# A change to a kernel

A Trainium2 kernel in Tile for eight cores. Each change is traced through the code before it is run; then its result is given, and at the end why.

## The inputs

From the reference program:

~~~python
D_MODEL = 1024
BATCH = 1
SEQ = 512
DEPTH = 2
N_MIXERS = 2
D_FF = 2816
NORM_EPS = 1e-6
CHUNK = 64
HG_DK = 128
HG_HEADS = D_MODEL // HG_DK
HG_DV = D_MODEL // HG_HEADS
HG_IN = 4 * D_MODEL
N_HG_LAYERS = (DEPTH + 1) // 2
GD_QK_HEADS = 8
GD_V_HEADS = 16
GD_DK = 128
GD_DV = 128
GD_KEY = GD_QK_HEADS * GD_DK
GD_VAL = GD_V_HEADS * GD_DV
GD_QKV = 2 * GD_KEY + GD_VAL
GD_CONV = 4
GD_IN = GD_QKV + GD_VAL + 2 * GD_V_HEADS
N_GD_LAYERS = DEPTH // 2
kernel_name = "hgrn2_gdn_macaron_sandwich_trunk"
_drawn_inputs = setup_float32
def setup_float32(seed: int = 0) -> dict:
    key = jax.random.key(0)
    ks = jax.random.split(key, 16)
    def nrm(k, shape, scale):
        return jax.random.normal(k, shape, jnp.float32) * scale
    dt = jnp.exp(jax.random.uniform(ks[13], (N_GD_LAYERS, GD_V_HEADS), jnp.float32,
                                    minval=math.log(1e-3), maxval=math.log(1e-1)))
    return {
        "x": nrm(ks[0], (BATCH, SEQ, D_MODEL), 1.0),
        "norm_gains": 1.0 + nrm(ks[1], (DEPTH, 6, D_MODEL), 0.02),
        "ffn1_w_in": nrm(ks[2], (DEPTH, D_MODEL, 2 * D_FF), D_MODEL ** -0.5),
        "ffn1_w_out": nrm(ks[3], (DEPTH, D_FF, D_MODEL), D_FF ** -0.5),
        "ffn2_w_in": nrm(ks[4], (DEPTH, D_MODEL, 2 * D_FF), D_MODEL ** -0.5),
        "ffn2_w_out": nrm(ks[5], (DEPTH, D_FF, D_MODEL), D_FF ** -0.5),
        "hg_w_in": nrm(ks[6], (N_HG_LAYERS, D_MODEL, HG_IN), D_MODEL ** -0.5),
        "hg_lower_bounds": 1.0 + nrm(ks[7], (N_HG_LAYERS, HG_HEADS * HG_DK), 0.1),
        "hg_norm_gain": 1.0 + nrm(ks[8], (N_HG_LAYERS, HG_DV), 0.02),
        "hg_w_out": nrm(ks[9], (N_HG_LAYERS, HG_HEADS * HG_DV, D_MODEL), D_MODEL ** -0.5),
        "gd_w_in": nrm(ks[10], (N_GD_LAYERS, D_MODEL, GD_IN), D_MODEL ** -0.5),
        "gd_conv_w": nrm(ks[11], (N_GD_LAYERS, GD_CONV, GD_QKV), GD_CONV ** -0.5),
        "gd_a_log": jnp.log(jax.random.uniform(ks[12], (N_GD_LAYERS, GD_V_HEADS), jnp.float32,
                                                minval=1.0, maxval=16.0)),
        "gd_dt_bias": dt + jnp.log(-jnp.expm1(-dt)),
        "gd_norm_gain": 1.0 + nrm(ks[14], (N_GD_LAYERS, GD_DV), 0.02),
        "gd_w_out": nrm(ks[15], (N_GD_LAYERS, GD_VAL, D_MODEL), GD_VAL ** -0.5),
    }
def setup_float32(seed=0):
    import zlib
    import numpy as np
    out = dict(_drawn_inputs(seed))
    spreads = {}
    factors = {}
    for name, (base, spread) in spreads.items():
        noise = np.random.default_rng([zlib.crc32(name.encode()), seed]).standard_normal(out[name].shape)
        drawn = base * np.exp(spread * noise) if base else spread * noise
        out[name] = __import__('jax').numpy.asarray(drawn.astype(out[name].dtype))
    for name, factor in factors.items():
        out[name] = (out[name] * factor).astype(out[name].dtype)
    return out
def setup_inputs():
    return {k: jnp.asarray(v).astype(jnp.bfloat16) for k, v in setup_float32(0).items()}
~~~

## The kernel

This version passes the check below. Parts that the changes do not touch are left out, as marked.

~~~python
import math
import numpy as np
from concourse import mybir
import concourse.bass as bass
AF = mybir.ActivationFunctionType
OP = mybir.AluOpType
BF = mybir.dt.bfloat16
F32 = mybir.dt.float32
# ... lines 9 to 15 stand in the diff
    p = np.arange(128)
    i, j = p[:, None], p[None, :]
    chunk = (i // 64) == (j // 64)
    ident = np.eye(128)
    sel = np.zeros((128, 64))
    for t in range(2):
        for r in range(8):
            for a in range(16):
                sel[r * 16 + a, t * 32 + t * 16 + a] = 1.0
    strict = chunk & (i < j)
    blk = (i // 16) == (j // 16)
    dm = strict & blk
    fm = strict & ~blk
    incl = chunk & (i <= j)
    tb = np.concatenate([ident, sel, np.ones((128, 128)), strict, -1.0 * dm, -1.0 * fm, incl], axis=1)
    group = ((i % 32) == (j % 32)).astype(np.float64)
    neg = np.where(incl, 0.0, -1e30)
    reset = np.broadcast_to((np.arange(256) % 64 != 0).astype(np.float64), (128, 256))
    tf = np.concatenate([group / 1024, group / 256, incl, chunk, neg, reset, ((i % 32) == np.arange(4)[None, :]) * np.array([[-1.0, -1.0, 1.0, 1.0]])], axis=1)
    return tb.astype(np.float32), np.ascontiguousarray(tf.astype(np.float32))
def kernel(tc, ins, outs):
    nc = tc.nc
    V, S, PE, GP = nc.vector, nc.scalar, nc.tensor, nc.gpsimd
    out = outs[0]
    tb_np, tf_np = _tables()
    import contextlib
    with contextlib.ExitStack() as es:
        pool = es.enter_context(tc.sbuf_pool(name="const", bufs=1))
        wp = es.enter_context(tc.sbuf_pool(name="w", bufs=1))
        wk = es.enter_context(tc.sbuf_pool(name="work", bufs=1))
        pm = es.enter_context(tc.psum_pool(name="pm", bufs=1))
        tff = nc.inline_tensor(tf_np, name="tff")
        nb = tb_np.shape[1]
        nf = tf_np.shape[1]
        cb = pool.tile([128, nb], BF, name="cb")
        cf = pool.tile([128, nf], F32, name="cf")
        cbf = nc.inline_tensor(tb_np.astype(mybir.dt.np(BF)), name="cbf")
        nc.sync.dma_start(out=cb[:], in_=cbf[:, :])
        S.dma_start(out=cf[:, 0:128], in_=tff[:, 0:128])
        pid = nc.sync.partition_id()
        apid = S.partition_id()
        ident = cb[:, 0:128]
        sel = [cb[:, 128 + 32 * t:160 + 32 * t] for t in range(2)]
        ones = cb[:, 192:320]
        strict = cb[:, 320:448]
        dmask = cb[:, 448:576]
        fmask = cb[:, 576:704]
        incl = cb[:, 704:832]
        group = cf[:, 0:128]
        group4 = cf[:, 128:256]
        ltri = cf[:, 256:384]
        chunkones = cf[:, 384:512]
        negm = cf[:, 512:640]
        reset = cf[:, 640:896]
# ... lines 70 to 93 left out
        def load(dst, src, key, rate=330e3):
# ... lines 95 to 178 left out
        ss_ = [[pool.tile([128, 8], F32, name=f"ss{h}{i}") for i in range(2)] for h in range(NH)]
# ... lines 180 to 208 left out
        def spawn(h, gen):
            up = running[0]
            up.kids += 1
            return Fiber(gen, 2 * stage[h] + h, up.uid + (-up.kids,))
# ... lines 213 to 245 left out
            return ap.tensor.name.startswith("bank")
# ... lines 247 to 271 left out
        V, S = Wrap(nc.vector, "dve"), Wrap(nc.scalar, "act")
# ... lines 273 to 276 left out
        def tt(dst, a, b, op, pool=True):
# ... lines 278 to 281 left out
        def sqr(dst, src):
            n = dst.free_size()
            return Op([("act", scost(src, n), lambda: RS.activation(dst, src, AF.Square)),
                       ("dve", vcost((src, dst), n), lambda: RV.tensor_tensor(dst, src, src, op=OP.mult))], [src], [dst])
        def scl(dst, src, col):
            n = dst.free_size()
            return Op([("act", scost(src, n, True), lambda: RS.activation(dst, src, AF.Copy, scale=col)),
                       ("dve", vcost((dst, src), n), lambda: RV.tensor_scalar(out=dst, in0=src, scalar1=col, scalar2=None, op0=OP.mult))], [src, col], [dst])
        def mm(dst, lhsT, rhs, start, stop, bulk=False):
            n = max(dst.free_size(), 64) * (4 if lhsT.dtype == F32 else 1)
            return Op([("pe", n / 1950.0, lambda: PE.matmul(dst, lhsT=lhsT, rhs=rhs, start=start, stop=stop, skip_group_check=True))],
                      [lhsT, rhs], [dst], bulk)
        def mmq(dst, pairs, start, stop, bulk=False):
# ... lines 295 to 317 left out
        def get(cls, spare=0, h=None):
            def free_():
                younger = h is not None and any(f is not None and not f.done and f.rank < me[h].rank for f in me)
                return len(stock[cls]) > spare + younger
            yield from wait(free_)
            return stock[cls].pop(0)
        def put(cls, *ts):
            stock[cls].extend(ts)
        def per(shape, dt, name):
            return [wk.tile(shape, dt, name=f"{name}_{h}", tag=f"{name}_{h}") for h in range(NH)]
        hT_, send_, recv_ = per([128, 8, 256], BF, "hT"), per([128, 2048], BF, "send"), per([128, 2048], BF, "recv")
        hf_, hs_, hb_, dg_ = per([128, 768], BF, "hf"), per([128, 4, 2, 32], BF, "hs"), per([128, 256], BF, "hb"), per([128, 128], BF, "dg")
        xc_, Ebc_ = per([128, 4, 259], BF, "xc"), per([128, 4, 128], F32, "Ebc")
        qk_ = per([128, 2, 2, 128], BF, "qk")
        oR_ = per([128, 8, 64], BF, "oR")
        sb_ = [[wk.tile([128, 128], BF, name=f"sb{e}{i}", tag=f"sb{e}{i}") for i in range(3)] for e in range(2)]
        sf_ = [[wk.tile([128, 128], F32, name=f"sf{e}{i}", tag=f"sf{e}{i}") for i in range(3)] for e in range(2)]
        passed = set()
        stage = [0] * NH
        me = [None] * NH
        ms = [None] * NH
        def sigm(dst, src):
            yield S.activation(dst, src, AF.Exp, scale=-1.0)
            yield S.activation(dst, dst, AF.Ln, scale=2.0 ** -64, bias=c64[0:dst.shape[0]])
            yield S.activation(dst, dst, AF.Exp, scale=-1.0, bias=ln64[0:dst.shape[0]])
        def sumsq(src):
            ss = yield from get("st")
            junk = yield from get("f1")
            yield S.activation(junk[:], src, AF.Square, accum_out=ss[:, 0:1])
            put("f1", junk)
            return ss
        def rstd(ss, grp, eps):
            pg = yield from get("bank")
            yield mm(pg[:, 0:1], grp, ss[:, 0:1], True, True)
            yield S.activation(ss[:, 1:2], pg[:, 0:1], AF.Ln, bias=eps[:])
            put("bank", pg)
            yield S.activation(ss[:, 1:2], ss[:, 1:2], AF.Exp, scale=-0.5)
            return ss[:, 1:2]
        def gather_x(h, rs, hb, gi):
            dg, hs, hT = dg_[h], hs_[h], hT_[h]
            yield V.tensor_scalar(out=dg[:], in0=ident, scalar1=rs, scalar2=None, op0=OP.mult)
            pt = yield from get("bank")
            for c in range(2):
                yield mm(pt[:, c * 128:(c + 1) * 128], hb[:, c * 128:(c + 1) * 128], dg[:], True, True)
            yield V.tensor_tensor(hs[:], pt[:, 0:256].rearrange("p (c q x) -> p q c x", c=2, q=4),
                                  gcol[:, gi].rearrange("p (q c) -> p q c", c=2).unsqueeze(3).to_broadcast([128, 4, 2, 32]), op=OP.mult)
            put("bank", pt)
            TLOG.append((hT.name if hasattr(hT,"name") else "hT", h, round(free["pe"], 2)))
            yield exch(hT[:], hs[:].rearrange("p q c x -> p (q c x)"), "R p f -> S p R f", True, h)
            hold[h] = False
        def post(h, m, gi, half, gnext):
            x, ss = xf[h], ss_[h][stage[h] % 2]
            junk, tmp = (yield from get("f1")), (yield from get("f1"))
            grp, eps = (group4, eps4) if half == 0.5 else (group, eps1)
            yield S.activation(junk[:], m[:, 0:256], AF.Square, accum_out=ss[:, 0:1])
            yield V.tensor_tensor(tmp[:], m[:, 0:256], gains[:, gi // 2], op=OP.mult)
            put("bank", m)
            pg = yield from get("bank")
            yield mm(pg[:, 0:1], grp, ss[:, 0:1], True, True)
# ... lines 377 to 391 stand in the diff
                hold[h] = False
                dst = out[0].rearrange("(h r x) (q j) -> h x q r j", h=NH, r=8, q=4)[h].rearrange("x q r j -> (x q) r j")
                for r, (key, eng) in ((0, ("sp", nc.sync)), (4, ("act", nc.scalar) if h == NH - 1 else ("sp", nc.sync))):
                    op = Op([("out", 0.8, lambda: eng.dma_start(out=dst[:, r:r + 4], in_=ro[:, r:r + 4]))], [ro[:]], [])
                    op.lag = 1.6
# ... lines 397 to 405 stand in the diff
            yield S.activation(q, q, AF.Exp, scale=-0.5)
            put("f1", junk, junk2, tmp)
            spawn(h, power(h, (stage[h] + 1) % 2))
            yield from gather_x(h, q, hb_[h], gnext)
        def power(h, i):
            junk = yield from get("f1")
            yield S.activation(junk[:], xf[h][:], AF.Square, scale=1.0 + 2.0 ** -21, accum_out=ss_[h][i][:, 4:5])
            put("f1", junk)
        def kview(hT, k):
            return hT[:].rearrange("p r (k t a) -> p k t r a", k=8, t=2)[:, k]
        def tview(ap):
            return ap.rearrange("p (t r a) -> p t r a", t=2, r=8)
        def nview(hT, k):
            return hT[:].rearrange("p r (k x) -> p k r x", k=8)[:, k]
        def nat(ap):
            return ap.rearrange("p (r x) -> p r x", r=8)
        def ffn(h, hT, wi, wo, key):
            require(key + "i")
            hf, send, recv = hf_[h][:].rearrange("p (k n) -> p k n", k=3), send_[h], recv_[h]
# ... lines 425 to 442 stand in the diff
            def up(f, dst, s, p):
# ... lines 444 to 451 stand in the diff
                r = 96 if k == 2 else 128
                return mm(pos[t, ch][:], hf[0:r, k, t * 128:(t + 1) * 128], wo[0:r, k, ch * 512:(ch + 1) * 512], k == 0, k == 2, bulk=True)
            def evac(t, ch):
# ... lines 455 to 468 stand in the diff
                hold[h] = True
                for ch in range(2):
                    if t:
                        pos[t, ch] = yield from get("bank")
                    for k in range(0 if t else 2, 3):
                        yield wout(t, ch, k)
                    ev.append(spawn(h, evac(t, ch)))
            yield from join(*ev)
            yield exch(recv[:], send[:], "R (S a) f -> S (R a) f", False, h)
            hold[h] = False
            ps = yield from get("bank")
            for t in range(2):
                i = yield mmq(ps[:, 0:256], [(sel[t], recv[:, t * 1024 + cq * 256:t * 1024 + cq * 256 + 256]) for cq in range(4)], t == 0, t == 1)
            ms[h] = ps
        def outproj(h, oR, w, nk):
            require("hgo" if nk == 8 else "gdo")
            ps = yield from get("bank")
            for k in range(nk):
                i = yield mmq(ps[:, 0:256], [(oR(k), w[k // 8][:, k % 8, cq * 256:cq * 256 + 256]) for cq in range(4)], k == 0, k == nk - 1)
            ms[h] = ps
        hg_S = [None]
        def hgrn(h, hT, wi, wo):
            require("hgi")
            r1 = send_[h][:].bitcast(F32).rearrange("p (i n) -> p i n", i=4)
            r2 = recv_[h][:].rearrange("p (i n) -> p i n", i=8)
            b, EI, sg = r1[:, 0], r1[:, 1], r1[:, 2]
            kk = r2[:, 0:2]
            vt = r2[:, 2].rearrange("p (t c) -> p t c", t=2)
            kt = r2[:, 3].rearrange("p (t c) -> p t c", t=2)
            At = r2[:, 4].rearrange("p (t c) -> p t c", t=2)
            qI, qE = r2[:, 5], r2[:, 6]
            fl = "p n c -> p (n c)"
            def proj(dst, g):
                for k in range(8):
                    i = yield mm(nat(dst), wi[:, k, g], nview(hT, k), k == 0, k == 7, bulk=True)
            def decay(pf):
                af = yield from get("f1")
                lf = yield from get("f1")
                yield S.activation(af[:], pf[:, 0:256], AF.Abs)
                yield S.activation(af[:], af[:], AF.Exp, scale=-1.0)
                yield S.activation(af[:], af[:], AF.Ln, bias=1.0)
                yield V.scalar_tensor_tensor(lf[:], pf[:, 0:256], 0.0, af[:], op0=OP.min, op1=OP.subtract)
                yield V.tensor_tensor_scan(b, reset, lf[:], initial=0.0, op0=OP.mult, op1=OP.add)
                c_ = lf
                yield V.scalar_tensor_tensor(c_[:], pf[:, 0:256], 0.0, af[:], op0=OP.max, op1=OP.add)
                put("bank", pf)
                put("f1", af)
                yield tt(c_[:], c_[:], b, OP.add)
                b4 = b.rearrange("p (n c) -> p n c", c=64)
                c4 = c_[:].rearrange("p (n c) -> p n c", c=64)
                bmid = b4[:, :, 32:33].to_broadcast([128, 4, 64])
                blast = b4[:, :, 63:64].to_broadcast([128, 4, 64])
                dk = yield from get("F")
                d4 = dk[:].rearrange("p (i n c) -> p i n c", i=2, c=64)
# ... lines 523 to 534 left out
            def values(pv):
# ... lines 536 to 538 left out
                yield from turn(vf[:], vt)
# ... lines 540 to 546 left out
            def swish(dst, src, bnk):
                yield from sigm(dst, src)
                yield V.tensor_tensor(dst, dst, src, op=OP.mult)
                put("bank", bnk)
            if h == 0:
                spawn(h, mixer_setup())
            pf = yield from get("bank")
            yield from proj(pf[:, 0:256], 1)
            box = []
            fd = spawn(h, decay_(pf, box))
            pq = yield from get("bank")
            yield from proj(pq[:, 0:256], 0)
            sq = yield from get("f1")
            fq = spawn(h, swish(sq[:], pq[:, 0:256], pq))
            pv = yield from get("bank")
            yield from proj(pv[:, 0:256], 2)
            fv = spawn(h, values(pv))
            def gate():
                pgt = yield from get("bank", 2)
                yield from proj(pgt[:, 0:256], 3)
                yield from swish(sg, pgt[:, 0:256], pgt)
            fg = spawn(h, gate())
            yield from join(fd, fq)
            E1 = box[0]
            yield tt(qI, sq[:], E1[:], OP.mult)
            put("f1", E1)
            fk = spawn(h, turn(kk[:, 0], kt))
# ... lines 574 to 576 left out
            yield tt(qE, sq[:], EI, OP.mult)
            put("f1", sq)
            yield V.scalar_tensor_tensor(At[:], psc[:, 0:256].rearrange("p (t c) -> p t c", t=2), 3e38, incl.unsqueeze(1).to_broadcast([128, 2, 128]), op0=OP.min, op1=OP.mult)
            put("bank", psc)
            yield from join(fk, fv)
            yield from wait(lambda: h == 0 or ("hg", h - 1) in passed)
            pkv = [(yield from get("bank")), (yield from get("bank"))]
            for t in range(2):
                for j in range(2):
                    yield mm(pkv[j][:, t * 128:(t + 1) * 128], kt[64 * j:64 * j + 64, t], vt[64 * j:64 * j + 64, t], True, True)
            po = yield from get("bank")
            for t in range(2):
                yield mm(po[:, t * 128:(t + 1) * 128], vt[:, t], At[:, t], t == 0, False)
            for n in range(4):
                t, j = n // 2, n % 2
                first = (h == 0 and n == 0)
                if not first:
                    Sf, Sb = hg_S[0]
                    yield mm(po[:, n * 64:(n + 1) * 64], Sb[:], qE[:, n * 64:(n + 1) * 64], False, n == 3)
# ... lines 596 to 601 left out
                else:
                    dcol = EI[:, n * 64 + 63:n * 64 + 64]
                    yield V.scalar_tensor_tensor(nSf[:], Sf[:], dcol, src, op0=OP.mult, op1=OP.add)
                yield cp(nSb[:], nSf[:])
                hg_S[0] = (nSf, nSb)
            passed.add(("hg", h))
# ... lines 608 to 610 left out
            yield S.activation(osq[:], po[:, 0:256], AF.Square)
            yield from join(fg)
            yield V.scalar_tensor_tensor(sg, po[:, 0:256], hgain[:, 0:1], sg, op0=OP.mult, op1=OP.mult)
            put("bank", po)
# ... lines 615 to 622 left out
            yield V.tensor_tensor(og[:], sg, rl[:], op=OP.mult)
# ... lines 624 to 628 left out
            if h == 0:
                spawn(h, diag_setup())
# ... lines 631 to 633 left out
        def gdn(h, hT, wi, wo):
# ... lines 635 to 644 left out
            vt = r2[:, 2].rearrange("p (t e) c -> p t e c", t=2)
            ktok = r3[:, 0:256].rearrange("p (t c) -> p t c", t=2)
            W2 = u4(r3[:, 256:768])
            col, fg2, ready = {}, [], set()
            names = ("y", "sp", "g", "Gc", "Gs", "kgs", "neg_eg")
            def proj(dst, c0):
                for k in range(8):
                    i = yield mm(nat(dst), wi[:, k, c0:c0 + 128], nview(hT, k), k == 0, k == 7, bulk=True)
            def gates(pba):
# ... lines 654 to 665 left out
                yield V.tensor_tensor(y[:], p[:, 0:8], dtb[:].rearrange("p t i -> p (t i)"), op=OP.add)
                put("bank", p)
                yield V.scalar_tensor_tensor(sp[:], y[:], -1.0, y[:], op0=OP.mult, op1=OP.min)
                yield S.activation(sp[:], sp[:], AF.Exp)
                yield S.activation(sp[:], sp[:], AF.Ln, bias=1.0)
                yield V.scalar_tensor_tensor(sp[:], y[:], 0.0, sp[:], op0=OP.max, op1=OP.add)
                yield V.tensor_tensor(two(g), four(sp)[:, :, 2:4], nega[:].unsqueeze(1).to_broadcast([128, 2, 2]), op=OP.mult)
# ... lines 673 to 680 left out
                yield V.scalar_tensor_tensor(two(Gs), two(Gc), -1.0, four(sp)[:, :, 0:2], op0=OP.mult, op1=OP.subtract)
                yield S.activation(fl(Ebc[:]), pb[:], AF.Exp)
                fg2.append(spawn(h, gates2()))
# ... lines 684 to 688 left out
            def gates2():
                Gc, Gs, kgs, neg_eg = (col[nm] for nm in names[3:])
                yield V.tensor_tensor(kgs[:, 0:4], Gc[:, 4:8], Gs[:, 0:4], op=OP.add)
                yield S.activation(kgs[:, 0:4], kgs[:, 0:4], AF.Exp)
                yield S.activation(neg_eg[:, 0:4], Gc[:, 0:4], AF.Exp)
                yield V.tensor_scalar(out=neg_eg[:, 0:4], in0=neg_eg[:, 0:4], scalar1=-1.0, scalar2=None, op0=OP.mult)
            def qk(i, src, bnk):
                yield from edge(i, 1)
                yield cp(xc[:, i, 3:259], src)
                passed.add(("x", i, h))
                if bnk is not None:
                    put("bank", bnk)
                p = yield from get("bank", 0, h)
                for j in range(4):
                    yield mm(p[:, 0:256], diag[:, i, j], xc[:, i, j:j + 256], j == 0, j == 3)
                s = yield from get("f1")
                yield from sigm(s[:], p[:, 0:256])
                yield V.tensor_tensor(s[:], s[:], p[:, 0:256], op=OP.mult)
                put("bank", p)
                sb = yield from get("s5")
                yield sqr(sb[:], s[:])
                p = yield from get("bank", 0, h)
                yield mm(p[:, 0:256], ones, sb[:], True, True)
                put("s5", sb)
                rl = yield from get("f1")
                yield S.activation(rl[:], p[:, 0:256], AF.Ln, bias=eps1[:])
                put("bank", p)
                yield S.activation(rl[:], rl[:], AF.Exp, scale=-0.5)
                yield V.scalar_tensor_tensor((qT, kT)[i].rearrange("p t c -> p (t c)"), s[:], (128 ** -0.5, 1.0)[i], rl[:], op0=OP.mult, op1=OP.mult)
                put("f1", s, rl)
            def vals(p):
                yield from edge(2, 2)
                for i in range(2):
                    yield cp(xc[:, 2 + i, 3:259], p[:, i * 256:(i + 1) * 256])
                passed.add(("x", 2, h))
                put("bank", p)
                p = yield from get("bank", 1, h)
                for t in range(2):
                    for i in range(2):
                        for j in range(4):
                            yield mm(p[:, (t * 2 + i) * 128:(t * 2 + i + 1) * 128], xc[:, 2 + i, j + t * 128:j + t * 128 + 128], diag[:, 2 + i, j], j == 0, j == 3)
                s = yield from get("F")
                yield from sigm(s[:], p[:])
                yield V.tensor_tensor(vt.rearrange("p t h v -> p (t h v)"), s[:], p[:], op=OP.mult)
                put("F", s)
                put("bank", p)
            def zgate(p):
                s = yield from get("F")
                yield from sigm(s[:], p[:])
                yield V.tensor_tensor(zs, s[:], p[:], op=OP.mult)
                put("F", s)
                put("bank", p)
            pba = yield from get("bank", 0, h)
            for r in range(2):
                i = yield mmq(pba[:, 0:256], [(wba[:, 4 * r + c], nview(hT, 4 * r + c)) for c in range(4)], r == 0, r == 1)
            fg = spawn(h, gates(pba))
            def edge(lo, n):
                if h:
                    yield from wait(lambda: ("x", lo, h - 1) in passed)
# ... lines 748 to 756 stand in the diff
                yield from proj(p[:, 256:512], 384)
                yield from vals(p)
            def gate():
                yield from join(fv)
                p = yield from get("bank", 1, h)
                yield from proj(p[:, 0:256], 512)
                yield from proj(p[:, 256:512], 640)
                yield from zgate(p)
            fv = spawn(h, values())
            fz = spawn(h, gate())
            yield from join(fk, fg)
            p = yield from get("bank", 0, h)
            for t in range(2):
                yield mm(p[:, t * 128:(t + 1) * 128], kT[:, t], kT[:, t], True, True)
            Lm, Dm = (yield from get("h1")), (yield from get("h1"))
            B = yield from get("B")
            for t in range(2):
                yield V.tensor_tensor(Lm[:, 2 * t:2 * t + 2], Gam[:, 2 * t:2 * t + 2], b3(p[:, t * 128:(t + 1) * 128], 2), op=OP.mult)
            put("bank", p)
            yield tt(Dm[:], Lm[:], b3(dmask), OP.mult)
            def side(Lm):
                p = yield from get("bank", 0, h)
                for t in range(2):
                    yield mm(p[:, t * 128:(t + 1) * 128], kT[:, t], ident, True, True)
                yield cp(fl(ktok), p[:, 0:256])
                put("bank", p)
                fw = spawn(h, weigh())
                yield from join(fq)
                p = yield from get("bank", 0, h)
                for t in range(2):
                    yield mm(p[:, t * 128:(t + 1) * 128], kT[:, t], qT[:, t], True, True)
                for t in range(2):
                    yield V.tensor_tensor(B[:, 2 * t:2 * t + 2, 128:256], Gam[:, 2 * t:2 * t + 2], b3(p[:, t * 128:(t + 1) * 128], 2), op=OP.mult)
                put("bank", p)
                yield tt(qTe.rearrange("p (t e) c -> p t e c", t=2), Ebc.rearrange("p (t e) c -> p t e c", t=2), qT.unsqueeze(2).to_broadcast([128, 2, 2, 128]), OP.mult)
                yield from join(fw)
            def prep():
                yield tt(Fm, Lm[:], b3(fmask), OP.mult)
                put("h1", Lm)
            def weigh():
                yield from join(fg2[0])
                by = lambda c: c[:, 0:4].rearrange("p (t e) -> p t e", t=2).unsqueeze(3).to_broadcast([128, 2, 2, 128])
                kt4 = ktok.unsqueeze(2).to_broadcast([128, 2, 2, 128])
                yield tt(B[:, :, 0:128].rearrange("p (t e) c -> p t e c", t=2), kt4, by(col["kgs"]), OP.mult)
                ready.add("B")
                yield tt(ek.rearrange("p (t e) c -> p t e c", t=2), kt4, by(col["neg_eg"]), OP.mult)
            fp = spawn(h, prep())
            fs = spawn(h, side(Lm))
            def mm4(lhs, rhs, add=None):
                p = yield from get("bank", 0, h)
                for u in range(4):
                    yield mm(p[:, u * 128:(u + 1) * 128], lhs[:, u], rhs[:, u], True, True)
                o = yield from get("h1")
                if add is None:
                    yield cp(fl(o[:]), p[:])
                else:
                    yield V.tensor_tensor(fl(o[:]), p[:], fl(add[:]), op=OP.add)
# ... lines 814 to 817 left out
            def both(*gens):
                boxes = [[] for _ in gens]
                fs_ = [spawn(h, task(b_, g_)) for b_, g_ in zip(boxes, gens)]
# ... lines 821 to 828 left out
            def plus1(o, a):
                yield tt(o[:], a[:], b3(ident), OP.add)
            fV = spawn(h, plus1(V1, Dt))
            D2, D2t = yield from both(mm4(Dt, Dm), mm4(Dm, Dt))
            yield from join(fV)
            put("h1", Dm, Dt)
            D4, D4t, V2 = yield from both(mm4(D2t, D2), mm4(D2, D2t), mm4(D2, V1, V1))
            put("h1", D2, D2t, V1)
            D8, V3 = yield from both(mm4(D4t, D4), mm4(D4, V2, V2))
            put("h1", D4, D4t, V2)
            (Rt,) = yield from both(mm4(D8, V3, V3))
            put("h1", D8, V3)
            def apply(lhs, rhs):
                pbs = [(yield from get("bank", 0, h)), (yield from get("bank", 0, h))]
                for u in range(4):
                    yield mm(pbs[u // 2][:, (u % 2) * 256:(u % 2) * 256 + 256], lhs[:, u], rhs[:, u], True, True)
                o = yield from get("B")
                for i in range(2):
                    yield cp(fl(o[:, 2 * i:2 * i + 2]), pbs[i][:])
                    put("bank", pbs[i])
                return o
            def first_apply():
                yield from join(fs)
                b1[0] = yield from apply(Rt, B)
                put("B", B)
                put("h1", Rt)
            b1 = [None]
            yield from join(fp)
            fb = spawn(h, first_apply())
            X, Xt = yield from both(mm4(Rt, Fm), mm4(Fm, Rt))
            IX, IXt = (yield from get("h1")), (yield from get("h1"))
            fi = spawn(h, plus1(IX, X)), spawn(h, plus1(IXt, Xt))
            (X2t,) = yield from both(mm4(X, Xt))
            yield from join(*fi)
            put("h1", X, Xt)
            p = yield from get("bank", 0, h)
            for u in range(4):
                yield mm(p[:, u * 128:(u + 1) * 128], ident, IXt[:, u], True, False)
                yield mm(p[:, u * 128:(u + 1) * 128], IX[:, u], X2t[:, u], False, True)
            Q = yield from get("h1")
            yield cp(fl(Q[:]), p[:])
            put("bank", p)
            put("h1", IX, IXt, X2t)
            yield from join(fb)
            B3 = yield from apply(Q, b1[0])
            put("B", b1[0])
            put("h1", Q)
            for j in range(2):
                p = yield from get("bank", 0, h)
                for u in range(4):
                    yield mm(p[:, u * 128:(u + 1) * 128], ek[64 * j:64 * j + 64, u], B3[64 * j:64 * j + 64, u, 0:128], True, True)
                yield cp(fl(Mt[:, j]), p[:])
                put("bank", p)
            p = yield from get("bank", 0, h)
            for u in range(4):
                yield mm(p[:, u * 128:(u + 1) * 128], ek[:, u], B3[:, u, 128:256], True, True)
            yield V.tensor_tensor(fl(W2), p[:], fl(qTe), op=OP.add)
            put("bank", p)
# ... lines 887 to 898 stand in the diff
                    t, j = n // 2, n % 2
# ... lines 900 to 911 stand in the diff
                        continue
                    nSb, nSf = sb_[e][(4 * h + n) % 3], sf_[e][(4 * h + n) % 3]
                    if first:
                        yield V.tensor_copy(nSf[:], sl)
                    else:
                        dcol = Ebc[:, u, j * 64 + 63:j * 64 + 64]
                        yield V.scalar_tensor_tensor(nSf[:], Sf[:], dcol, sl, op0=OP.mult, op1=OP.add)
                    yield cp(nSb[:], nSf[:])
                    gd_S[e] = (nSb, nSf)
            ogt, zg = (yield from get("h1")), (yield from get("F"))
            og = fl(ogt[:]).rearrange("p (s e x) -> p s e x", s=8, e=2)
            zp = zs.rearrange("p (e t c) -> p e t c", e=2, t=2)
            z4 = zg[:].rearrange("p (t e c) -> p t e c", t=2, e=2)
# ... lines 925 to 937 stand in the diff
                yield S.activation(rl[:], rl[:], AF.Exp, scale=-0.5)
                yield V.tensor_tensor(og[:, 4 * t:4 * t + 4].rearrange("p s e x -> p e s x"), z4[:, t].rearrange("p e (s x) -> p e s x", s=4),
                                      rl[:].rearrange("p (e s x) -> p e s x", e=2, s=4), op=OP.mult)
                put("f1", rl)
            ff = [spawn(h, finish(t)) for t in range(2)]
            yield from join(*[spawn(h, scan(e)) for e in range(2)])
            passed.add(("gd", h))
# ... lines 945 to 951 stand in the diff
            oR = oR_[h]
            yield exch(oR[:], og.rearrange("p s e x -> p s (e x)"), "R p S f -> S p R f", False, h)
            hold[h] = False
            put("h1", ogt)
            yield from outproj(h, lambda k: oR[:, k // 2, (k % 2) * 32:(k % 2) * 32 + 32], wo, 16)
        subs = []
        for l in range(2):
            subs.append((l * 6 + 0, 0.5, "ffn", (l, 0)))
            subs.append((l * 6 + 2, 1.0, "hg" if l == 0 else "gd", None))
            subs.append((l * 6 + 4, 0.5, "ffn", (l, 1)))
        def warmup(n):
            p = yield from get("bank")
            for i in range(n):
                yield mm(p[:], ident, cb[:, 192:704], True, True)
            put("bank", p)
        def first_columns():
            p = yield from get("bank")
            yield mm(p[:, 0:96], gr[:], ident[0:96, 0:96], True, True)
            yield V.tensor_copy(gcol[:].rearrange("p i k -> p (i k)"), p[:, 0:96])
            put("bank", p)
        def mixer_setup():
            yield V.tensor_copy(negb[:], negm)
            yield V.tensor_copy(dtb[:, :, 2:4], ab[:, 1].unsqueeze(1).to_broadcast([128, 2, 2]))
            p = yield from get("bank")
            yield mm(p[:, 0:32], rows[:], ident[0:32, 0:32], True, True)
            yield V.tensor_copy(cols[:], p[:, 0:32])
            put("bank", p)
            yield S.activation(nega[:], ab[:, 0], AF.Exp)
            yield V.tensor_scalar(out=nega[:], in0=nega[:], scalar1=-1.0, scalar2=None, op0=OP.mult)
        def diag_setup():
            for i in range(4):
                for j in range(4):
                    yield scl(diag[:, i, j], ident, cols[:, 4 * i + j:4 * i + j + 1])
        def half_net(h):
            if h == 0:
                spawn(h, warmup(6))
                spawn(h, first_columns())
            ss = yield from sumsq(xb[:, h])
            yield cp(xf[h][:], xb[:, h])
            spawn(h, power(h, 0))
            rs = yield from rstd(ss, group, eps1)
            yield from gather_x(h, rs, xb[:, h], 0)
            put("st", ss)
            if h == 0:
                spawn(h, warmup(5))
            for si, (gi, half, kind, key) in enumerate(subs):
                stage[h] = si
                me[h].rank = 2 * si + h
                if kind == "ffn":
                    yield from ffn(h, hT_[h], *w_f[key], f"f{key[0] * 2 + key[1]}")
                elif kind == "hg":
                    yield from hgrn(h, hT_[h], *w_hg)
                else:
                    yield from gdn(h, hT_[h], *w_gd)
# ... lines 1006 to 1061 left out
        with tc.manual_schedule(engines={ET.PE, ET.Activation, ET.DVE, ET.SP}):
            print("END", play(BIAS))
            print("MODEL", TLOG)
~~~

## The check

Each version is built for the chip and then run in the instruction-level simulator with its race detector on. The run must end, and the outputs must be finite and agree with the reference within bounds. A version can fail by a data race, a semaphore race, a deadlock, NaN or inf, wrong values, a read of memory that it has not written, or a refusal by the build. The simulator fills memory that was never written with NaN and refuses most reads of bytes that still belong to an earlier tile. Tile gives a tile its slot at its first write; tiles of one tag take their slots in the order in which the code first writes them, while other ready work may be reordered; a deadlock over slots is found when the kernel is built.

## Change 1, to the kernel above

~~~diff
--- before.py
+++ after.py
@@ -9,7 +9,7 @@
 G8 = [list(range(8))]
 NH = 2
 EPS = 1e-6
-BIAS = {(1, -5, 0): 0.15, (0, -15, 0): 0.2, (0, -13, 0): 0.75, (0, 29): -0.15, (0, -43, 1): -0.5, (1, -32, 0): -0.45, (0, -63, 0): -0.1, (0, 18): -0.1, (0, -44, 0): -0.5, (1, -29, 0): 0.4, (1, -40, 0): -0.5, (0, -5, 0): -0.1, (0, -9, 0): 0.15, (0, 12): -0.5, (1, -69, 0): 0.55, (1, -16, 0): -0.2, (1, -48, 0): -0.4, (1, -19, 0): -0.35, (1, -2, 0): 0.05, (0, -30, 0): 0.3, (0, 8): -0.1, (1, -47, 0): -0.5, (0, 14): -0.4, (0, -39, 0): 0.4, (0, -61, 0): -0.1, (0, -20, 0): 0.15, (0, -32, 0): 0.4, (0, -35, 0): 0.75, (1, 12): -0.35, (1, 13): -0.15, (0, -74, 0): -0.1, (0, -34, 0): 0.35, (1, 6): -0.1, (1, -17, 0): -0.4, (1, -26, 0): 0.35, (0, 6): -0.2, (0, -73, 0): 0.4, (0, -68, 0): 0.5, (1, -63, 0): 1.45, (1, -31, 0): 0.4, (1, -62, 0): 0.45, (1, -52, 0): 0.15, (0, -66, 0): 0.6, (1, -8, 0): -0.1, (1, 7): 0.55, (1, 8): -0.5, (1, -56, 0): 0.35, (1, -14, 0): 0.2, (1, 31): 0.15, (0, -23, 0): 0.3, (0, 21): 0.1, (1, -28, 0): -0.15, (1, -55, 0): 0.4, (1, -6, 0): 0.15, (1, -4, 0): -0.35, (0, 31): 0.1, (0, -50, 0): 0.25, (1, -36, 0): -0.1, (0, -48, 0): -0.5, (0, 25): -0.1, (1, 25): 0.15, (1, -25, 0): 0.7, (0, -49, 0): -0.15, (1, -10, 0): 0.25, (1, -21, 0): 0.25, (1, -51, 0): 0.05, (1, -60, 0): -0.1, (0, -29, 0): -0.5, (0, -28, 0): -0.35, (0, 7): -0.1, (0, -16, 0): 0.05, (1, -23, 0): 0.55, (1, -20, 0): 0.65, (1, -39, 0): -0.1, (1, -66, 0): -0.3, (0, -11, 0): 0.4, (1, 32): -0.2, (1, -30, 0): 0.1, (1, -46, 0): 0.1, (0, -24, 0): -0.1, (0, -20, 1): -0.25, (0, -45, 0): 0.1, (1, 24): 0.3, (0, -37, 0): -0.05, (0, -57, 0): 0.1, (1, -33, 0): 0.3, (1, -1, 0): 0.35, (0, -1, 0): -0.3, (0, 2): -0.15, (0, 27): 0.15, (1, 15): 0.1, (0, -17, 0): 0.15, (1, -27, 0): 0.4, (0, -41, 0): -0.1, (1, 0): 0.6, (0, 24): -0.15, (0, 26): 0.15, (1, -58, 0): 0.05, (0, -43, 0): -0.2, (0, -46, -1, 0): 0.1, (0, 10): -0.15, (0, -47, 0): 0.55, (1, -59, 0): -0.25, (1, -57, 0): 0.1, (1, -42, 0): 0.3, (0, 11): -0.2, (1, -38, 0): -0.2, (1, -39, 1): 0.3, (1, -41, -1, 0): 0.3, (1, 18): -0.4, (0, -59, 0): 0.5, (0, -18, 0): 0.15, (0, 13): 0.05, (1, -41, 0): 0.3, (0, -70, 0): 0.3, (0, -7, 0): -0.3, (1, 9): -0.5, (1, -65, 0): 0.45, (1, -61, 0): 1.15, (0, -25, 0): 0.65, (0, -38, 0): 0.6, (0, -36, 0): 0.45, (0, -71, 0): -0.4, (0, 28): 0.3, (0, -67, 0): 0.4, (1, -50, 0): 0.1, (1, -15, 0): -0.4, (0, -62, 0): -0.3, (0, -33, 0): 0.3, (1, -24, 0): 0.55, (0, 32): -0.35, (1, 19): -0.1, (0, 16): -0.4, (0, 15): -0.1, (0, -60, 0): 0.1, (1, -38, 2): -0.3, (0, 20): 0.2, (0, -27, 0): -0.5, (1, -35, -1, 0): 0.2, (1, -34, 0): -0.1, (0, -26, 0): -0.15, (1, 28): -0.2, (1, -43, 0): -0.1, (0, -54, 0): -0.2, (0, -31, 0): 0.3}
+BIAS = {}
 def input_shard_spec():
     return {}
 def _tables():
@@ -377,15 +377,16 @@
             rs = ss[:, 1:2]
             hold[h] = True
             if gnext is not None:
+                pq = yield from get("bank")
                 junk2 = yield from get("f1")
                 yield V.scalar_tensor_tensor(junk2[:], x[:], 2.0, tmp[:], op0=OP.mult, op1=OP.mult, accum_out=ss[:, 3:4])
                 yield S.activation(junk[:], tmp[:], AF.Square, accum_out=ss[:, 2:3])
             yield S.activation(rs, pg[:, 0:1], AF.Ln, bias=eps[:])
             if gnext is not None:
-                yield mm(pg[:, 8:11], group, ss[:, 2:5], True, True)
+                yield mm(pq[:, 0:3], group, ss[:, 2:5], True, True)
+            put("bank", pg)
             yield S.activation(rs, rs, AF.Exp, scale=-0.5)
             if gnext is None:
-                put("bank", pg)
                 xo, ro = hb_[h], hT_[h]
                 yield V.scalar_tensor_tensor(xo[:], tmp[:], rs, xf[h][:], op0=OP.mult, op1=OP.add)
                 yield exch(ro[:], xo[:], "R (q x) f -> S (x q) R f", True, h, sizes=dict(q=4))
@@ -397,9 +398,9 @@
                     yield op
                 return
             q = ss[:, 5:6]
-            yield V.tensor_scalar(out=q, in0=pg[:, 8:9], scalar1=rs, scalar2=pg[:, 9:10], op0=OP.mult, op1=OP.add)
-            yield V.tensor_scalar(out=q, in0=q, scalar1=rs, scalar2=pg[:, 10:11], op0=OP.mult, op1=OP.add)
-            put("bank", pg)
+            yield V.tensor_scalar(out=q, in0=pq[:, 0:1], scalar1=rs, scalar2=pq[:, 1:2], op0=OP.mult, op1=OP.add)
+            yield V.tensor_scalar(out=q, in0=q, scalar1=rs, scalar2=pq[:, 2:3], op0=OP.mult, op1=OP.add)
+            put("bank", pq)
             yield V.scalar_tensor_tensor(x[:], tmp[:], rs, x[:], op0=OP.mult, op1=OP.add)
             yield S.activation(q, q, AF.Ln, bias=eps1[:])
             yield cp(hb_[h][:], x[:])
@@ -425,18 +426,19 @@
             def proj(dst, g, c0, n):
                 for k in range(8):
                     i = yield mm(tview(dst), wi[:, k, g, c0:c0 + n], kview(hT, k), k == 0, k == 7, bulk=True)
-            def act(s, p, q):
+            def act(s, p, bank):
                 yield from sigm(s, p)
                 yield V.tensor_tensor(s, s, p, op=OP.mult)
+                put("bank", bank)
             pg01 = yield from get("bank", 1)
             yield from proj(pg01[:, 0:256], 0, 0, 128)
             yield from proj(pg01[:, 256:512], 0, 128, 128)
             s01 = yield from get("F")
-            a01 = spawn(h, act(s01[:], pg01[:], 0))
-            pgu2 = yield from get("bank", 1)
-            yield from proj(pgu2[0:96, 0:256], 0, 256, 96)
+            a01 = spawn(h, act(s01[:], pg01[:], pg01))
+            pg2 = yield from get("bank", 1)
+            yield from proj(pg2[0:96, 0:256], 0, 256, 96)
             s2 = yield from get("f1")
-            a2 = spawn(h, act(s2[0:96], pgu2[0:96, 0:256], 0))
+            a2 = spawn(h, act(s2[0:96], pg2[0:96, 0:256], pg2))
             pu01 = yield from get("bank", 1)
             yield from proj(pu01[:, 0:256], 1, 0, 128)
             yield from proj(pu01[:, 256:512], 1, 128, 128)
@@ -444,8 +446,9 @@
                 yield from join(f)
                 yield V.tensor_tensor(dst, s, p, op=OP.mult)
             u01 = spawn(h, up(a01, hf[:, 0:2].rearrange("p k n -> p (k n)"), s01[:], pu01[:]))
-            yield from proj(pgu2[0:96, 256:512], 1, 256, 96)
-            u2 = spawn(h, up(a2, hf[0:96, 2], s2[0:96], pgu2[0:96, 256:512]))
+            pu2 = yield from get("bank", 1)
+            yield from proj(pu2[0:96, 0:256], 1, 256, 96)
+            u2 = spawn(h, up(a2, hf[0:96, 2], s2[0:96], pu2[0:96, 0:256]))
             require(key + "o")
             pos = {}
             def wout(t, ch, k):
@@ -455,14 +458,14 @@
                 yield cp(send[:, t * 1024 + ch * 512:t * 1024 + (ch + 1) * 512], pos[t, ch][:])
                 put("bank", pos[t, ch])
             yield from join(u01)
-            put("bank", pg01, pu01)
+            put("bank", pu01)
             put("F", s01)
             for ch in range(2):
                 pos[0, ch] = yield from get("bank")
                 for k in range(2):
                     yield wout(0, ch, k)
             yield from join(u2)
-            put("bank", pgu2)
+            put("bank", pu2)
             put("f1", s2)
             ev = []
             for t in range(2):
@@ -748,9 +751,10 @@
                     yield V.tensor_copy(xc[:, lo:lo + n, 0:3], xc_[h - 1][:, lo:lo + n, 256:259])
             p = yield from get("bank", 0, h)
             yield from proj(p[:, 0:256], 128)
-            fk = spawn(h, qk(1, p[:, 0:256], None))
-            yield from proj(p[:, 256:512], 0)
-            fq = spawn(h, qk(0, p[:, 256:512], p))
+            fk = spawn(h, qk(1, p[:, 0:256], p))
+            p = yield from get("bank", 0, h)
+            yield from proj(p[:, 0:256], 0)
+            fq = spawn(h, qk(0, p[:, 0:256], p))
             def values():
                 p = yield from get("bank", 1, h)
                 yield from proj(p[:, 0:256], 256)
@@ -887,12 +891,13 @@
             yield from join(fv)
             yield from wait(lambda: h == 0 or ("gd", h - 1) in passed)
             pS = [(yield from get("bank", 0, h)), (yield from get("bank", 0, h))]
-            po = yield from get("bank", 0, h)
-            for j in range(2):
-                for u in range(4):
-                    yield mm(pS[j][:, u * 128:(u + 1) * 128], B3[64 * j:64 * j + 64, u, 0:128], vt[64 * j:64 * j + 64, u // 2, u % 2], u == 0, False)
+            po = [(yield from get("bank", 0, h)), (yield from get("bank", 0, h))]
+            for e in range(2):
+                for n in range(4):
+                    t, j = n // 2, n % 2
+                    yield mm(pS[e][:, n * 128:(n + 1) * 128], B3[64 * j:64 * j + 64, 2 * t + e, 0:128], vt[64 * j:64 * j + 64, t, e], n == 0, False)
             for u in range(4):
-                yield mm(po[:, u * 128:(u + 1) * 128], vt[:, u // 2, u % 2], B3[:, u, 128:256], u == 0, False)
+                yield mm(po[u // 2][:, (u % 2) * 128:(u % 2) * 128 + 128], vt[:, u // 2, u % 2], B3[:, u, 128:256], u % 2 == 0, False)
             put("B", B3)
             def scan(e):
                 for n in range(4):
@@ -900,12 +905,12 @@
                     u = t * 2 + e
                     first = (h == 0 and n == 0)
                     last = (h == NH - 1 and n == 3)
-                    sl = pS[j][:, u * 128:(u + 1) * 128]
+                    sl = pS[e][:, n * 128:(n + 1) * 128]
                     if not first:
                         Sb, Sf = gd_S[e]
                         if not last:
                             yield mm(sl, Mt[:, j, u], Sb[:], False, True)
-                        yield mm(po[:, u * 128 + j * 64:u * 128 + j * 64 + 64], Sb[:], W2[:, u, j * 64:j * 64 + 64], False, True)
+                        yield mm(po[t][:, e * 128 + j * 64:e * 128 + j * 64 + 64], Sb[:], W2[:, u, j * 64:j * 64 + 64], False, True)
                     if j == 1:
                         passed.add(("po", h, t, e))
                     if last:
@@ -925,13 +930,14 @@
             def finish(t):
                 yield from wait(lambda: all(("po", h, t, e) in passed for e in range(2)))
                 osq = yield from get("s5")
-                o = po[:, t * 256:(t + 1) * 256]
+                o = po[t][:, 0:256]
                 yield S.activation(osq[:], o, AF.Square)
                 p = yield from get("bank", 0, h)
                 yield mm(p[:, 0:256], ones, osq[:], True, True)
                 put("s5", osq)
                 yield from join(fz)
                 yield V.scalar_tensor_tensor(z4[:, t], o.rearrange("p (e c) -> p e c", e=2), hgain[:, 1:2], zp[:, :, t], op0=OP.mult, op1=OP.mult)
+                put("bank", po[t])
                 rl = yield from get("f1")
                 yield S.activation(rl[:], p[:, 0:256], AF.Ln, scale=1.0 / 128, bias=eps1[:])
                 put("bank", p)
@@ -945,7 +951,6 @@
             put("bank", *pS)
             hold[h] = True
             yield from join(*ff)
-            put("bank", po)
             put("F", zg)
             for nm in names:
                 put("st", col[nm])
~~~

### Trace

1. The hunks, in the diff's order.
 - `BIAS = {}`: the table passed to `play(BIAS)` is emptied; the order and lane choice of scheduled operations change.
 - `post`: a second bank `pq` takes the three-column product formerly at `pg[:, 8:11]`; `pg` is returned earlier.
 - `ffn` first part: `act` takes a bank and returns it; `pgu2` splits into `pg2` and `pu2`.
 - `ffn` second part: `u2` uses `pu2[0:96, 0:256]`, and the later `put` calls follow.
 - `gdn` projections: `qk(1, ...)` and `qk(0, ...)` get one bank each.
 - `gdn` state products: `pS` is indexed by `e` with column block `n`, formerly by `j` with column block `u`; `po` becomes two banks.
 - `scan`: `sl` and the `po` slice are re-indexed.
 - `finish`: it reads `po[t][:, 0:256]` and returns `po[t]` itself; the later `put("bank", po)` is gone.

2. `BIAS`. Does an empty table drop a dependence? The key tuples only go into `play`, whose body is left out. Fibers still use `join`, `wait` and `get` in the printed code. No buffer or index is tied to a key in the printed lines. Nothing wrong shows here, though the order of issue across fibers will differ.

3. `post`. With `gnext` set, `pq` is taken, then `ss[:, 3:4]` is written by VectorE and `ss[:, 2:3]` by ScalarE. `ss[:, 4:5]` comes from the earlier `power` fiber. Then `mm(pq[:, 0:3], group, ss[:, 2:5], True, True)` writes three columns on 128 partitions. The two `tensor_scalar` reads take `pq` columns 0, 1 and 2, the old 8, 9 and 10. Each has one tensor input from PSUM, and pointer scalars do not count against that limit. `pg` is returned after `S.activation(rs, pg[:, 0:1], AF.Ln, bias=eps[:])`, its last reader. With `gnext` None, `pq` is never named, since that branch returns. The names and values agree.

4. Can `post` starve while it holds `pg` and asks for `pq`? `m` goes back by `put("bank", m)` before `pg` is taken, so the fiber holds two at most. Other holders must all be waiting too for a cycle. The size of `stock["bank"]` is in left-out lines, so no total can be formed; no closed cycle follows from the printed lines.

5. `ffn`. `a01 = spawn(h, act(s01[:], pg01[:], pg01))` reads `pg01` in `sigm` and in the multiply, then does `put("bank", bank)`. No later line reads `pg01`: `up` uses `s01` and `pu01`. `a2` does the same with `pg2[0:96, 0:256]`. `pu2` is written by eight matmuls, k = 0 with start and k = 7 with stop, over 96 partitions and 256 columns. `up(a2, ...)` reads exactly those. `put("bank", pu2)` follows `join(u2)`, and `put("bank", pu01)` follows `join(u01)`. Each bank is returned once. The act fibers need no further bank, so a wait for `pu2` is fed by their `put`. This hunk closes.

6. `gdn` projections. Is the rebinding of `p` dangerous? `qk(1, p[:, 0:256], p)` binds its arguments at the call, before `p = yield from get("bank", 0, h)`. Each `qk` copies `src` into `xc` and then returns `bnk`, which is not None in both. The old shared bank had been returned by the second user only; now each returns its own. This closes.

7. `po`. For u = 0, 1, 2, 3 the target is `po[0]` columns 0 and 128, then `po[1]` columns 0 and 128. Start is true at u = 0 and 2, the first matmul in each bank, so the bank's bits are cleared once and the second block overwrites. The operands `vt[:, u // 2, u % 2]` and `B3[:, u, 128:256]` span 128 rows, so one row position serves. `scan` adds at `e * 128 + j * 64` in `po[t]`; with u = 2t + e this is the old location. For e = 1, n = 3 that is `po[1][:, 192:256]`. `finish(t)` waits until both `("po", h, t, e)` are in `passed`, set after n = 2t + 1. The last read of `po[t]` is the `scalar_tensor_tensor` into `z4[:, t]`, before `put("bank", po[t])`. This is sound.

8. `pS` by value. For e = 0: n = 0 gives t = 0, j = 0, block 0:128 with start; n = 1 gives t = 0, j = 1, block 128:256; n = 2 gives t = 1, j = 0, block 256:384; n = 3 gives t = 1, j = 1, block 384:512. Only n = 0 has start, so the other blocks find clear bits and overwrite. `scan` reads `pS[e][:, n * 128:(n + 1) * 128]`, and u = 2t + e matches `2 * t + e`. The four blocks fill 512 fp32 columns, one bank. Arithmetic and flags agree, if the writes land.

9. `pS` by row position. Which array rows do these matmuls use? The operands are `B3[64 * j:64 * j + 64, 2 * t + e, 0:128]` and `vt[64 * j:64 * j + 64, t, e]`, K = 64. So j = 0 starts at partition 0 and j = 1 at partition 64: row tiles (0, 0) and (64, 0). Each output spans 128 partitions, so all four quadrants of the bank. In the old loop `pS[j]` gave each row tile its own bank. In the new loop the bank `pS[0]` receives row tiles 0, 64, 0, 64 in turn, and `pS[1]` the same.

10. Does anything order the n = 0 and n = 1 matmuls? The Trainium skill's page on PSUM says that different row tiles cannot access the same bank at the same time, that software must synchronise them, and that two such TensorE writes into one bank and quadrant raise `PSUM_COLLISION`. Its TensorE page says that matmuls in distinct row groups run concurrently, starting about 4 ns apart. FIFO order of start and end does not keep their writes apart. Both are issued by one fiber, back to back unless another fiber's matmul falls between, and neither reads the other's output. Tile gives two TensorE instructions on one bank only queue order, which does not suffice across row tiles. No semaphore or wait stands between the two `yield mm` calls.

11. Do other places mix row tiles in a bank? In `hgrn`, `pkv[j]` keeps one bank per j. The `Mt` loop takes a fresh `p` for each j. Later `mm(sl, Mt[:, j, u], Sb[:], False, True)` uses all 128 rows. So the conflict arises only in the re-indexed `pS` loop.

12. Does holding four banks (`pS`, `po`) hang? `finish` needs one more each and the second half waits for `("gd", h - 1)` before taking its own four. Transient holders return theirs. With the pool size unprinted, no cycle is established; this ranks below step 10.

13. Weighing: steps 3 and 5 to 8 keep values, names and flags right. Step 10 is met on both halves with three row-tile alternations per bank and nothing between them to order the writes. The forecast is a PSUM bank conflict between matmuls of different row tiles in `pS[e]`, reported as a race.

Verdict before the run: it fails with a data race (chance of passing: 16 in 100).

### Result

The version failed with a data race.

~~~text
concourse.bass_interp.WorkerRaceCondition: Worker process crashed during simulation: 1 (exit code 1), 2 (exit code 1), 3 (exit code 1), 4 (exit code 1), 5 (exit code 1), 6 (exit code 1), 7 (exit code 1), 8 (exit code 1)
Worker 1 raised bass_rust.PsumBankConflict: PSUM bank conflict (core 0): PE WRITE(bank1_171) and the earlier PE WRITE(bank1_171) both use PSUM bank 1, partitions 0-31, and nothing orders them: the earlier instruction is PE instruction #1812 and engine PE is only synchronized with PE instructions through #1776. PSUM collision: two Tensor Engine matmuls from different row tiles (stationary operands at SBUF partitions 0 and 64, tiling mode 64x128) write the same PSUM bank quadrant (partitions 0-127 and 0-127) without ordering. The PE array runs different row tiles of one tiling mode concurrently; [cut]
Prior Instruction I-1749 :  PE Matmult out=[dt.float32@bank1_171_set:[[512, 128], [1, 128]]] in=[dt.bfloat16@recv_0_255_set+1024:[[2048, 64], [1, 128]], dt.bfloat16@B2_218_set:[[1024, 64], [1, 128]]] start_tensor_calc=True stop_tensor_calc=False tile_size=(64, 128) tile_position=(0, 0) ldweights=False  layer=timed_kernel
Current Instruction I-1750 :  PE Matmult out=[dt.float32@bank1_171_set+128:[[512, 128], [1, 128]]] in=[dt.bfloat16@recv_0_255_set+132096:[[2048, 64], [1, 128]], dt.bfloat16@B2_218_set+65536:[[1024, 64], [1, 128]]] start_tensor_calc=False stop_tensor_calc=False tile_size=(64, 128) tile_position=(64, 0) ldweights=False  layer=timed_kernel
Prior Instruction Traceback:
File "kernel.py", line 1068, in kernel
print("END", play(BIAS))
File "kernel.py", line 1059, in play
instr = fn()
File "kernel.py", line 292, in <lambda>
return Op([("pe", n / 1950.0, lambda: PE.matmul(dst, lhsT=lhsT, rhs=rhs, start=start, stop=stop, skip_group_ch
~~~

## Trying a fix

Step 10 found this fault: I-1749 and I-1750 are n = 0 and n = 1 for one e, at tile_position (0, 0) and (64, 0), both writing bank1_171, the second at column 128. Indexing pS by j gives each row tile its own bank; the split po can stay.

~~~diff
--- before.py
+++ after.py
@@ -893,8 +893,7 @@
             pS = [(yield from get("bank", 0, h)), (yield from get("bank", 0, h))]
             po = [(yield from get("bank", 0, h)), (yield from get("bank", 0, h))]
-            for e in range(2):
-                for n in range(4):
-                    t, j = n // 2, n % 2
-                    yield mm(pS[e][:, n * 128:(n + 1) * 128], B3[64 * j:64 * j + 64, 2 * t + e, 0:128], vt[64 * j:64 * j + 64, t, e], n == 0, False)
+            for j in range(2):
+                for u in range(4):
+                    yield mm(pS[j][:, u * 128:(u + 1) * 128], B3[64 * j:64 * j + 64, u, 0:128], vt[64 * j:64 * j + 64, u // 2, u % 2], u == 0, False)
             for u in range(4):
                 yield mm(po[u // 2][:, (u % 2) * 128:(u % 2) * 128 + 128], vt[:, u // 2, u % 2], B3[:, u, 128:256], u % 2 == 0, False)
@@ -906,5 +905,5 @@
                     first = (h == 0 and n == 0)
                     last = (h == NH - 1 and n == 3)
-                    sl = pS[e][:, n * 128:(n + 1) * 128]
+                    sl = pS[j][:, u * 128:(u + 1) * 128]
                     if not first:
                         Sb, Sf = gd_S[e]
~~~

Each pS bank now takes four K = 64 matmuls of one row tile, which start only at u = 0, and scan reads the block with the same j and u. The bank count stays at four, two for pS and two for po, so no new wait arises. Both scans again share each pS bank, as in the passing kernel. The remaining risk is a second fault, hidden by this crash, in the new issue order or another split bank. Chance of passing: 88 in 100.

The patched version passed the check.

The pass confirms that one row tile per `pS` bank in the product loop removes the reported conflict. The patch cures the fault rather than quieting the check, and asks for no further bank. It gives up one part of the change: both `scan(0)` and `scan(1)` again use both `pS` banks. The other split banks passed only together, so no hunk is proven alone. The patched version was not run on a chip.

## Why change 1 failed

The deciding rule comes from the Trainium skill's PSUM page: two row tiles may not write one bank quadrant at the same time, and software must synchronise them. Tile gives two TensorE instructions on one bank only queue order, and the message counts the two writes as unordered. Before the change, `pS[j]` protected these lines, since each bank took the products of one row tile.

The fault is not only the simulator's: the same page reports error 1004 on trn2 for such writes at four or more fp32 columns per matmul, and these have 128. This kernel was not run on a chip.

The trace in hindsight. The forecast was right. Steps 9 and 10 decided it, and both hold: the message shows the first pair of the kind that they derived. Step 3 is wrong in one detail that changes nothing: the second `tensor_scalar` has `in0=q`, which is in SBUF, so it takes no tensor input from PSUM, only the pointer scalar `pq[:, 2:3]`.

Steps 2, 4 and 12 rested on left-out lines, the body of `play` and the bank stock. The patched version settles their doubts for the check: it keeps the empty `BIAS`, the second bank in `post` and the four banks of `pS` and `po`, and the run ended. The value and flag arguments of step 8 were not run to an end, since the patch removes that layout.

To carry over. When partial sums are regrouped into PSUM banks, list for each bank the start partitions of the operands of all matmuls with fewer than 128 rows; two different row tiles of one tiling mode writing one bank quadrant need real synchronisation or separate banks, even when columns are disjoint and the flags are right.
